# A change to a kernel

A Trainium2 kernel in Tile for eight cores. Each change is traced through the code before it is run; then its result is given, and at the end why.

## The inputs

From the reference program:

~~~python
D_MODEL = 1024
BATCH = 1
SEQ = 2048
DEPTH = 1
MIX_W = D_MODEL
POOL_W = MIX_W // 2
POOL_GROUPS = 4
POOL_GC = POOL_W // POOL_GROUPS
POOL_WINDOWS = (2, 4, 8, 16)
RWKV_C = MIX_W - POOL_W
HEAD_N = 64
N_HEAD = RWKV_C // HEAD_N
DECAY_LORA = 64
ICLR_LORA = 64
GATE_LORA = 128
SHIFT_COLS = 3 * RWKV_C + DECAY_LORA + ICLR_LORA + GATE_LORA
IN_COLS = POOL_W + SHIFT_COLS
D_FF = ((8 * D_MODEL // 3 + 255) // 256) * 256
RMS_EPS = 1e-6
GN_EPS = 64e-5
kernel_name = "hybrid_pool_rwkv7_adaln_block"
_drawn_inputs = setup_float32
def setup_float32(seed: int = 0) -> dict:
    key = jax.random.key(0)
    ks = iter(jax.random.split(key, 32))
    f32 = jnp.float32
    nrm = lambda shape, s: jax.random.normal(next(ks), shape, f32) * s
    uni = lambda shape, lo, hi: jax.random.uniform(next(ks), shape, f32, lo, hi)
    L, D, C = DEPTH, D_MODEL, RWKV_C
    return {
        "x": nrm((BATCH, SEQ, D), 1.0),
        "c": nrm((BATCH, D), 1.0),
        "ada_w": nrm((L, D, 6 * D), D ** -0.5),
        "ada_b": nrm((L, 6 * D), 0.02),
        "norm1_g": 1.0 + nrm((L, D), 0.02),
        "w_in": nrm((L, D, IN_COLS), D ** -0.5),
        "mu_shift": uni((L, SHIFT_COLS), 0.05, 0.95),
        "pool_w": nrm((L, POOL_GROUPS, POOL_GC, POOL_GC), POOL_GC ** -0.5),
        "pool_scale": 1.0 + nrm((L, POOL_W), 0.1),
        "w0": uni((L, C), -6.0, -1.0),
        "w_decay_up": nrm((L, DECAY_LORA, C), 0.5 * DECAY_LORA ** -0.5),
        "a0": nrm((L, C), 0.1),
        "w_iclr_up": nrm((L, ICLR_LORA, C), 0.5 * ICLR_LORA ** -0.5),
        "w_gate_up": nrm((L, GATE_LORA, C), GATE_LORA ** -0.5),
        "k_k": 0.85 + nrm((L, C), 0.02),
        "k_a": 1.0 + nrm((L, C), 0.02),
        "r_k": nrm((L, C), 0.1),
        "lnx_w": 1.0 + nrm((L, C), 0.02),
        "lnx_b": nrm((L, C), 0.02),
        "w_out": nrm((L, MIX_W, D), MIX_W ** -0.5),
        "norm2_g": 1.0 + nrm((L, D), 0.02),
        "w_ffn_gu": nrm((L, D, 2 * D_FF), D ** -0.5),
        "w_ffn_down": nrm((L, D_FF, D), D_FF ** -0.5),
        "final_g": 1.0 + nrm((D,), 0.02),
    }
def setup_float32(seed=0):
    import zlib
    import numpy as np
    out = dict(_drawn_inputs(seed))
    spreads = {}
    factors = {'norm1_g': 4.846,
     'w_decay_up': 10.176,
     'a0': 5.698,
     'k_a': 3.525,
     'lnx_w': 200.0,
     'lnx_b': 200.0,
     'norm2_g': 20.513,
     'final_g': 24.374,
     'pool_scale': 6.029,
     'k_k': 64.0}
    for name, (base, spread) in spreads.items():
        noise = np.random.default_rng([zlib.crc32(name.encode()), seed]).standard_normal(out[name].shape)
        drawn = base * np.exp(spread * noise) if base else spread * noise
        out[name] = __import__('jax').numpy.asarray(drawn.astype(out[name].dtype))
    for name, factor in factors.items():
        out[name] = (out[name] * factor).astype(out[name].dtype)
    return out
def setup_inputs():
    return {k: jnp.asarray(v).astype(jnp.bfloat16) for k, v in setup_float32(0).items()}
~~~

## The kernel

This version passes the check below.

~~~python
import ml_dtypes
import numpy as np
import concourse.bass as bass
import concourse.tile as tile
from concourse import mybir
from concourse.libnrt import PhysicalAddress, get_dma_mask_from_physical, logical_to_physical_core_id
BF = mybir.dt.bfloat16
F32 = mybir.dt.float32
AF = mybir.ActivationFunctionType
ALU = mybir.AluOpType
NCORE = 8
GROUPS = [list(range(NCORE))]
D = 1024
KD = 8
T = 2048
NT = T // NCORE
HALO = 16
NX = NT + HALO
POOL_W = 512
RC = 512
NP = 4
NCH = NT // 64
NU = NP * NCH
FF = 2816
NF = FF // 128
FA = 2
FB = 16
WINDOWS = (2, 4, 8, 16)
LAM = float(np.exp(-0.5))
RMS_EPS = 1e-6
GN_EPS = 64e-5
def input_shard_spec():
    return {}
def _bf(a):
    return np.ascontiguousarray(np.asarray(a, np.float32).astype(ml_dtypes.bfloat16))
def _constants():
    ident = np.eye(128)
    blk = np.kron(np.eye(2), np.ones((64, 64)))
    ones = np.ones((128, 128))
    ci = np.concatenate([np.eye(64) - 1.0 / 64] * 2, axis=0)
    r = np.arange(64)
    strict = (r[:, None] < r[None, :]).astype(np.float32)
    incl = (r[:, None] <= r[None, :]).astype(np.float32)
    low = (r[:, None] > r[None, :]).astype(np.float32)
    m = np.concatenate([-0.5 * strict, -0.5 * incl, strict, incl, -0.5 * low], axis=1)
    mask = np.concatenate([m, m], axis=0)
    reset = np.ones((128, NT))
    reset[:, ::64] = 0.0
    eye2 = np.concatenate([np.eye(64)] * 2, axis=0)
    sel = np.kron(np.eye(2), np.ones((64, 1)))
    return _bf(np.concatenate([ident, ones, ci, mask, reset, eye2, sel, blk], axis=1))
def _percore():
    tab = np.zeros((NCORE, 80), np.float32)
    for c in range(NCORE):
        tab[c, 0] = 1.0 if c > 0 else 0.0
        for q in range(7):
            tab[c, 1 + q] = 1.0 if q < c else 0.0
            tab[c, 65 + q] = 0.0 if q < c else 1.0
    return tab
def _poolfix():
    tab = np.zeros((NCORE, 64), np.float32)
    for c in range(NCORE):
        for g, w in enumerate(WINDOWS):
            for t in range(16):
                tab[c, g * 16 + t] = 1.0 / min(c * NT + t + 1, w)
    return tab
def kernel(tc, ins, outs):
    nc = tc.nc
    out = outs[0]
    pid = nc.partition_id()
    V, S, P, G, Q = nc.vector, nc.scalar, nc.tensor, nc.gpsimd, nc.sync
    cst_np = _constants()
    NCST = cst_np.shape[1]
    cst_d = nc.inline_tensor(cst_np, name="cst")
    core_d = nc.inline_tensor(_percore(), name="pcore")
    pfix_d = nc.inline_tensor(_poolfix(), name="pfix")
    x = ins["x"][0]
    ada_w = ins["ada_w"][0]
    w_in = ins["w_in"][0]
    from contextlib import ExitStack
    ctx = ExitStack()
    with ctx:
        cp = ctx.enter_context(tc.sbuf_pool(name="cp", bufs=1))
        ps = ctx.enter_context(tc.psum_pool(name="ps", bufs=1))
        gup = ExitStack()
        wgp = gup.enter_context(tc.sbuf_pool(name="wgp", bufs=1, side="right"))
        def psum(tag, shape, dt=F32):
            return ps.tile(shape, dt, name=tag, tag=tag, bufs={"a": 3, "b": 5}[tag])
        def ct(shape, dt, name):
            return cp.tile(shape, dt, name=name)
        cst = ct([128, NCST], BF, "cst")
        off = [0]
        def cut(n):
            off[0] += n
            return cst[:, off[0] - n:off[0]]
        ident, ones, ci, mask, reset, eye2, sel, blk = cut(128), cut(128), cut(64), cut(320), cut(NT), cut(64), cut(2), cut(128)
        pcore = ct([128, 80], F32, "pcore")
        pfix = ct([128, 64], F32, "pfix")
        par = ct([128, 112], F32, "par")
        xT = ct([128, KD, NT], BF, "xT")
        mixT = ct([128, KD, NT], BF, "mixT")
        gm1 = ct([128, 8], F32, "gm1")
        m2 = ct([128, 4, 8], F32, "m2")
        g2b = ct([128, D], BF, "g2b")
        gm2 = ct([128, 8], F32, "gm2")
        mh = ct([128, 1], F32, "mh")
        w_out = wgp.tile([128, KD, D], BF, name="w_out")
        guA = wgp.tile([128, KD, 2, FA * 128], BF, name="guA")
        zctx = ExitStack()
        zp = zctx.enter_context(tc.sbuf_pool(name="zp", bufs=1))
        def zt(shape, dt, name, bufs=1):
            return zp.tile(shape, dt, name=name, tag=name, bufs=bufs)
        zwctx = ExitStack()
        zwp = zwctx.enter_context(tc.sbuf_pool(name="zw", bufs=1, side="right"))
        def zw(shape, dt, name, bufs=1):
            return zwp.tile(shape, dt, name=name, tag=name, bufs=bufs)
        win = zw([128, KD, POOL_W + 3 * RC + 256], BF, "win")
        sxctx = ExitStack()
        sxp = sxctx.enter_context(tc.sbuf_pool(name="sx", bufs=1, side="right"))
        def sx(shape, dt, name, bufs=1):
            return sxp.tile(shape, dt, name=name, tag=name, bufs=bufs)
        LC = POOL_W + 3 * RC
        xr = sx([128, 2, D], BF, "xr")
        xh = sx([HALO, D], BF, "xh")
        ada = sx([128, 6, D], BF, "ada")
        stc = sx([1, 128], BF, "stc")
        stg = sx([128, 128], BF, "stg")
        adar = ada_w.rearrange("k (j n) -> k j n", j=6)[bass.ds(pid * 128, 128), :, :]
        winr = w_in.rearrange("(k p) n -> p k n", p=128)
        hb = ((pid + 7) % 8) * NT + (NT - HALO)
        S.dma_start(out=cst[:, 0:128], in_=cst_d[:, 0:128])
        Q.dma_start(out=stc[:], in_=ins["c"][:, bass.ds(pid * 128, 128)])
        Q.dma_start(out=ada[:, 0:2, :], in_=adar[:, 0:2, :])
        Q.dma_start(out=xh[:], in_=x[bass.ds(hb, HALO), :])
        for b in range(2):
            Q.dma_start(out=xr[:, b], in_=x[bass.ds(pid * NT + b * 128, 128), :])
        warm = zt([128, 512], BF, "warm")
        V.memset(warm[:], 0.0)
        table = zt([1, 1], F32, "table")
        G.memset(table[:], 0.0)
        S.activation(table[:], table[:], AF.Tanh)
        def warm_up(n, pwm=None):
            pwm = psum("b", [128, 512]) if pwm is None else pwm
            for _ in range(n):
                P.matmul(pwm[:], lhsT=warm[:, 0:128], rhs=warm[:], start=True, stop=True)
        warm_up(9)
        cact = zt([128, 1], BF, "cact")
        cth = zt([128, 1], F32, "cth")
        ptc = psum("b", [128, 8], BF)[:, 0:1]
        P.transpose(ptc, stc[:], ident[0:1, 0:1])
        c_tanh = S.activation(cth[:], ptc, AF.Tanh, scale=0.5)
        V.scalar_tensor_tensor(cact[:], cth[:], 1.0, ptc, ALU.add, ALU.mult)
        row = 0
        prow = {}
        for i, (nm, n) in enumerate((("norm1_g", 8), ("mu_shift", 14), ("w0", 4), ("a0", 4), ("k_k", 4), ("k_a", 4), ("r_k", 4),
                                     ("norm2_g", 8), ("pool_scale", 4), ("lnx_w", 4), ("lnx_b", 4), ("ada_b", 48))):
            prow[nm] = row
            src = ins[nm].rearrange("a (n p) -> (a n) p", p=128)
            (G if i % 2 and n < 48 else Q).dma_start(out=stg[row:row + n, :], in_=src)
            row += n
        npar = row
        G.dma_start(out=pcore[:], in_=core_d[bass.ds(pid, 1), :].broadcast_to([128, 80]))
        wdec = zt([128, 2, RC], BF, "wdec")
        wgt = zt([128, RC], BF, "wgt")
        pw = zt([128, 4, 128], BF, "pw")
        V.memset(wdec[64:128, 0, :], 0.0)
        V.memset(wdec[0:64, 1, :], 0.0)
        Q.dma_start(out=win[:, :, LC:LC + 256], in_=winr[:, :, LC:LC + 256])
        Q.dma_start(out=cst[:, 128:], in_=cst_d[:, 128:])
        Q.dma_start(out=wdec[0:64, 0, :], in_=ins["w_decay_up"][0])
        Q.dma_start(out=wdec[64:128, 1, :], in_=ins["w_iclr_up"][0])
        for c0 in (2 * RC, RC, 3 * RC):
            Q.dma_start(out=win[:, :, c0:c0 + RC], in_=winr[:, :, c0:c0 + RC])
        Q.dma_start(out=ada[:, 2:, :], in_=adar[:, 2:, :])
        Q.dma_start(out=win[:, :, 0:POOL_W], in_=winr[:, :, 0:POOL_W])
        Q.dma_start(out=wgt[:], in_=ins["w_gate_up"][0])
        Q.dma_start(out=pfix[:], in_=pfix_d[bass.ds(pid, 1), :].broadcast_to([128, 64]))
        Q.dma_start(out=pw[:], in_=ins["pool_w"][0].rearrange("g c d -> c g d"))
        gur = ins["w_ffn_gu"][0].rearrange("(k p) (o n) -> p k o n", p=128, o=2)
        def load_gu(dst, f0, f1):
            b = 0 if f0 < FA else FA if f0 < FB else FB
            for o in range(2):
                Q.dma_start(out=dst[:, :, o, (f0 - b) * 128:(f1 - b) * 128], in_=gur[:, :, o, f0 * 128:f1 * 128])
        Q.dma_start(out=w_out[:], in_=ins["w_out"][0].rearrange("(k p) n -> p k n", p=128))
        load_gu(guA, 0, FA)
        def evac(dst, src):
            nc.any.tensor_copy(dst, src)
        V.memset(mh[:], -0.5)
        def mod_local(j0, n, snd):
            pm = psum("b", [128, 32])
            for j in range(n):
                for i in range(8):
                    P.matmul(pm[:, j * 8 + i:j * 8 + i + 1], lhsT=ada[:, j0 + j, i * 128:i * 128 + 128], rhs=cact[:], start=True, stop=True)
            V.tensor_scalar(snd, pm[:, 0:n * 8], 0.5, None, ALU.mult)
        m1s = sx([128, 16], F32, "m1s")
        m1 = sx([128, NCORE, 16], F32, "m1")
        mod_local(0, 2, m1s[:])
        sq = sx([128, D], BF, "sq", 2)
        sqb = sx([128, D], BF, "sq", 2)
        sst = sx([128, 4], F32, "sst")
        V.memset(sst[:, 2:3], 1.0)
        V.memset(sst[:, 3:4], 1.0)
        V.tensor_tensor_reduce(sqb[0:HALO], xh[:], xh[:], 1.0, 0.0, ALU.mult, ALU.add, sst[0:HALO, 2:3])
        S.activation(sq[:], xr[:, 0], AF.Square, accum_out=sst[:, 0:1])
        V.tensor_tensor_reduce(sqb[:], xr[:, 1], xr[:, 1], 1.0, 0.0, ALU.mult, ALU.add, sst[:, 1:2])
        msq = V.tensor_scalar(sst[:, 0:3], sst[:, 0:3], 1.0 / D, RMS_EPS, ALU.mult, ALU.add)
        with tc.collective(replica_groups=GROUPS, shared_outs=[m1[:]], sems=1) as cc:
            inc = cc.remote_dma_broadcast_einops(m1[:], m1s[:], remote_sem=cc.sems[0], repeat="R p f -> S p R f")
            cc.wait_inc(cc.sems[0], inc, acquire=[m1[:]])
        G.tensor_tensor(sst[:, 0:3], sst[:, 0:3], mh[:].broadcast_to([128, 3]), ALU.pow)
        def prm(nm, i):
            return par[:, prow[nm] + i:prow[nm] + i + 1]
        def prms(nm, n=4):
            return par[:, prow[nm]:prow[nm] + n]
        for kk in range(0, KD, 2):
            pt = psum("b", [128, 2, NT], BF)
            for k in (kk, kk + 1):
                for b in range(2):
                    P.transpose(pt[:, k - kk, b * 128:b * 128 + 128], xr[:, b, k * 128:k * 128 + 128], ident)
            S.copy(xT[:, kk:kk + 2, :], pt[:])
        ptp = psum("b", [128, 128], BF)
        P.transpose(ptp[:, 0:npar], stg[0:npar, :], ident[0:npar, 0:npar])
        V.tensor_copy(par[:, 0:npar], ptp[:, 0:npar])
        warm_up(3, psum("a", [128, 512]))
        dgr = sx([128, 3, 128], BF, "dgr")
        for i in (2, 0, 1):
            dg_last = V.tensor_scalar(dgr[:, i], ident, sst[:, i:i + 1], None, ALU.mult)
        ms1 = sx([128, 16], F32, "ms1")
        V.tensor_reduce(ms1[:], m1[:].rearrange("p r f -> p f r"), mybir.AxisListType.X, ALU.add)
        V.tensor_tensor(ms1[:], ms1[:], prms("ada_b", 16), ALU.add)
        V.scalar_tensor_tensor(gm1, ms1[:, 8:16], 1.0, prms("norm1_g", 8), ALU.add, ALU.mult)
        sh1 = ms1
        hT = zt([128, KD, NX], BF, "hT")
        for k in range(KD):
            px = psum("ababab"[k] if k < 6 else "b", [128, 512])
            if k > 5:
                warm_up(1, px)
            P.matmul(px[:, 0:HALO], lhsT=xh[:, k * 128:k * 128 + 128], rhs=dgr[0:HALO, 2, 0:HALO], start=True, stop=True)
            for b in range(2):
                P.matmul(px[:, HALO + b * 128:HALO + b * 128 + 128], lhsT=xr[:, b, k * 128:k * 128 + 128], rhs=dgr[:, b], start=True, stop=True)
            if k % 2:
                S.activation(hT[:, k, :], px[:, 0:NX], AF.Identity, scale=gm1[:, k:k + 1], bias=sh1[:, k:k + 1])
            else:
                V.tensor_scalar(hT[:, k, :], px[:, 0:NX], gm1[:, k:k + 1], sh1[:, k:k + 1], ALU.mult, ALU.add)
            if k % 4 == 3:
                V.tensor_scalar(hT[:, k - 3:k + 1, 0:HALO], hT[:, k - 3:k + 1, 0:HALO], pcore[:, 0:1], None, ALU.mult)
        omm = ct([128, 14], F32, "omm")
        V.tensor_scalar(omm[:], prms("mu_shift", 14), -1.0, 1.0, ALU.mult, ALU.add)
        hw = ct([128, 2, 4], F32, "hw")
        V.tensor_scalar(hw[:, 0], prms("w0"), 0.5, None, ALU.mult)
        V.tensor_scalar(hw[:, 1], prms("a0"), 0.5, None, ALU.mult)
        hka = ct([128, 4], F32, "hka")
        oka = ct([128, 4], F32, "oka")
        V.tensor_scalar(hka[:], prms("k_a"), 0.5, None, ALU.mult)
        V.tensor_scalar(oka[:], prms("k_a"), -0.5, 1.0, ALU.mult, ALU.add)
        warm_up(2, psum("a", [128, 512]))
        def zcols(c0):
            pz = psum("a", [128, 512])
            for k in range(KD):
                P.matmul(pz[:, 0:NT + 1], lhsT=win[:, k, c0:c0 + 128], rhs=hT[:, k, HALO - 1:NX], start=(k == 0), stop=(k == KD - 1))
            return pz
        def shifted(c0, dst):
            i = (c0 - POOL_W) // 128
            pz = zcols(c0)
            t = zt([128, NT], F32, "zs", 2)
            S.activation(t[:], pz[:, 0:NT], AF.Copy, scale=prm("mu_shift", i))
            V.scalar_tensor_tensor(dst, pz[:, 1:NT + 1], omm[:, i:i + 1], t[:], ALU.mult, ALU.add)
        l1 = zt([128, NT], BF, "l1")
        l2 = zt([128, NT], BF, "l2")
        shifted(LC, l1[:])
        S.activation(l1[0:64, :], l1[0:64, :], AF.Tanh)
        H2 = (slice(0, 64), slice(64, 128))
        snd = [zt([128, 2 * 128 + 64 * (g == 0)], BF, f"snd{g}") for g in range(2)]
        QY = zt([128, NP, NCH, 128], BF, "QY")
        GW, GB = ([None] * NP for _ in range(2))
        late, gating, tanhs, ends, pool_end, pe_end = [], [], [], [], [], []
        def ch(ap):
            return ap.rearrange("p (c t) -> p c t", t=64)
        def bc(ap, n=64):
            return ap.unsqueeze(2).broadcast_to([128, ap.shape[1], n])
        kTs, aTs, css, rnbs = [], [], [], []
        for q in range(NP):
            kT = zt([128, NT], BF, f"kT{q}")
            shifted(POOL_W + RC + q * 128, kT[:])
            ksq = zt([128, NT], BF, "ksq", 2)
            S.activation(ksq[:], kT[:], AF.Square, scale=prm("k_k", q))
            pu = psum("b", [128, 512])
            P.matmul(pu[:, 0:NT], lhsT=wdec[:, 0, q * 128:q * 128 + 128], rhs=l1[:], start=True, stop=True)
            P.matmul(pu[:, NT:2 * NT], lhsT=wdec[:, 1, q * 128:q * 128 + 128], rhs=l1[:], start=True, stop=True)
            sg = zt([128, NT], F32, "sg", 2)
            aT = zt([128, NT], BF, f"aT{q}")
            S.activation(sg[:], pu[:, 0:NT], AF.Tanh, bias=hw[:, 0, q:q + 1], scale=0.5)
            S.activation(aT[:], pu[:, NT:2 * NT], AF.Tanh, bias=hw[:, 1, q:q + 1], scale=0.5)
            V.tensor_scalar(sg[:], sg[:], 1.0, None, ALU.add)
            pk = psum("b", [128, 2, 2])
            for b in range(2):
                P.matmul(pk[:, b, :], lhsT=ksq[:, b * 128:b * 128 + 128], rhs=sel, start=True, stop=True)
            rn = zt([128, 2, 2], F32, "rn", 2)
            rnb = zt([128, 2, 2], BF, f"rnb{q}")
            V.tensor_scalar(rn[:], pk[:], 1e-24, None, ALU.max)
            G.tensor_tensor(rnb[:], rn[:], mh[:].unsqueeze(2).broadcast_to([128, 2, 2]), ALU.pow)
            rnbs.append(rnb)
            cs = zt([128, NT], F32, f"cs{q}")
            V.tensor_tensor_scan(cs[:], reset, sg[:], 0.0, ALU.mult, ALU.add)
            kTs.append(kT)
            aTs.append(aT)
            css.append(cs)
        m2s = ct([128, 32], F32, "m2s")
        mod_local(2, 4, m2s[:])
        V.tensor_copy(snd[0][:, 256:288], m2s[:])
        V.tensor_tensor(snd[0][:, 288:320], m2s[:], snd[0][:, 256:288], ALU.subtract)
        sxctx.close()
        exctx = ExitStack()
        exp_ = exctx.enter_context(tc.sbuf_pool(name="ex", bufs=1, side="right"))
        def ex(shape, dt, name, bufs=1):
            return exp_.tile(shape, dt, name=name, tag=name, bufs=bufs)
        def spread(pr, t):
            for b in range(2):
                for i, h in enumerate(H2):
                    P.matmul(pr[h, b * 128:b * 128 + 128], lhsT=t[:, b, i:i + 1].broadcast_to([128, 64]), rhs=ident, start=True, stop=True)
        def pair(q):
            rT = zt([128, NT], BF, "rT", 4)
            vT = zt([128, NT], BF, "vT", 4)
            kT, aT, cs = kTs[q], aTs[q], css[q]
            shifted(POOL_W + q * 128, rT[:])
            csv = ch(cs[:])
            Ep = zt([128, NCH, 66], BF, "Ep", 2)
            Em = zt([128, NT], BF, "Em", 2)
            lamc = zt([128, NCH], F32, "lamc", 2)
            lamn = zt([128, NCH], F32, "lamn", 2)
            G.memset(Ep[:, :, 0:2], 1.0)
            S.activation(Ep[:, :, 2:66], csv, AF.Exp, scale=-0.5 * LAM)
            S.activation(Em[:], cs[:], AF.Exp, scale=0.5 * LAM)
            S.activation(lamc[:], csv[:, :, 63], AF.Exp, scale=-0.5 * LAM)
            kp = zt([128, NT], BF, "kp", 4)
            V.tensor_scalar(kp[:], aT[:], hka[:, q:q + 1], oka[:, q:q + 1], ALU.mult, ALU.add)
            V.tensor_tensor(kp[:], kp[:], kT[:], ALU.mult)
            yield
            shifted(POOL_W + 2 * RC + q * 128, vT[:])
            kkn = zt([128, NT], BF, "kkn", 2)
            pr = psum("b", [128, 512])
            spread(pr, rnbs[q])
            V.scalar_tensor_tensor(kkn[:], kT[:], prm("k_k", q), pr[:, 0:NT], ALU.mult, ALU.mult)
            AR = zt([128, NCH, 128], BF, "AR", 4)
            Bt = zt([128, NT], BF, "Bt", 4)
            Kt = zt([128, NT], BF, "Kt", 4)
            Bh = zt([128, NT], BF, "Bh", 4)
            Kh = zt([128, NT], BF, "Kh", 4)
            V.tensor_tensor(AR[:, :, 0:64], ch(kkn[:]), Ep[:, :, 1:65], ALU.mult)
            V.scalar_tensor_tensor(Bt[:], aT[:], 1.0, kkn[:], ALU.add, ALU.mult)
            V.tensor_tensor(Bt[:], Bt[:], Em[:], ALU.mult)
            V.tensor_tensor(Kt[:], kp[:], Em[:], ALU.mult)
            V.tensor_tensor(AR[:, :, 64:128], ch(rT[:]), Ep[:, :, 2:66], ALU.mult)
            G.tensor_scalar(lamn[:], lamc[:], -0.5, None, ALU.mult)
            G.tensor_tensor(ch(Bh[:]), ch(Bt[:]), bc(lamn[:]), ALU.mult)
            G.tensor_tensor(ch(Kh[:]), ch(Kt[:]), bc(lamc[:]), ALU.mult)
            dg = zt([128, NCH, 64], BF, "dg", 4)
            G.tensor_tensor(dg[:], eye2.unsqueeze(1).broadcast_to([128, NCH, 64]), bc(lamc[:]), ALU.mult)
            yield
            W = ex([128, NCH, 320], BF, "W", 4)
            tk = ex([128, NCH, 320], BF, "tk", 4)
            N = zt([128, NCH, 192], BF, "N", 8)
            for c in range(NCH):
                cl = slice(c * 64, c * 64 + 64)
                pw_ = psum("b", [128, 512])
                for lo, hi, A, B in ((0, 128, Bt[:, cl], AR[:, c, :]), (128, 256, Kt[:, cl], AR[:, c, :]), (256, 320, AR[:, c, 0:64], Bt[:, cl])):
                    for h in H2:
                        P.matmul(pw_[h, lo:hi], lhsT=A[h], rhs=B[h], start=True, stop=True)
                V.tensor_tensor(W[:, c, :], pw_[:, 0:320], mask, ALU.mult)
            pool_end[:] = [G.tensor_tensor(N[:, :, 64:128], W[:, :, 0:64], eye2.unsqueeze(1).broadcast_to([128, NCH, 64]), ALU.add)]
            rkk = zt([128, NT], BF, "rkk", 4)
            G.tensor_tensor(rkk[:], rT[:], kp[:], ALU.mult)
            blk_r = zt([128, 128], BF, "blk_r", 4)
            G.tensor_scalar(blk_r[:], blk, prm("r_k", q), None, ALU.mult)
            yield
            pn = [psum("b", [128, 512]) for _ in range(2)]
            for c in range(NCH):
                o = (c % 2) * 192
                for lo, A, B in ((0, 256, 0), (128, 0, 256)):
                    for h in H2:
                        P.matmul(pn[c // 2][h, o + lo:o + lo + 64], lhsT=W[h, c, A:A + 64], rhs=W[h, c, B:B + 64], start=True, stop=True)
            for g in range(2):
                pv = pn[g][:, 0:384].rearrange("p (c b i) -> p c b i", c=2, b=3)
                nv = N[:, 2 * g:2 * g + 2, :].rearrange("p c (b i) -> p c b i", b=3)
                evac(nv[:, :, 0:3:2, :], pv[:, :, 0:3:2, :])
            yield
            for g in range(2):
                pt = psum("b", [128, 512])
                for c in (2 * g, 2 * g + 1):
                    cl = slice(c * 64, c * 64 + 64)
                    o = (c % 2) * 256
                    for i, (A, B) in enumerate(((vT[:, cl], ci), (Bh[:, cl], eye2), (Kh[:, cl], eye2), (AR[:, c, 0:64], eye2))):
                        for h in H2:
                            P.matmul(pt[h, o + i * 64:o + i * 64 + 64], lhsT=A[h], rhs=B[h], start=True, stop=True)
                evac(tk[:, 2 * g:2 * g + 2, 0:256], pt[:].rearrange("p (c f) -> p c f", c=2))
            if q == 0:
                shifted(LC + 128, l2[:])
                tanhs.append(S.activation(l2[:], l2[:], AF.Tanh, scale=0.5))
                V.tensor_scalar(l2[:], l2[:], 0.5, 0.5, ALU.mult, ALU.add)
            for it in range(5):
                last = it == 4
                N2 = zt([128, NCH, 192], BF, "N", 8)
                for g in range(2):
                    pn = psum("b", [128, 512])
                    for c in (2 * g, 2 * g + 1):
                        o = (c % 2) * 192
                        lo = 64 if last else 0
                        for h in H2:
                            P.matmul(pn[h, o + lo:o + 128], lhsT=N[h, c, 128:192], rhs=N[h, c, lo:128], start=True, stop=True)
                        if not last:
                            for h in H2:
                                P.matmul(pn[h, o + 128:o + 192], lhsT=N[h, c, 0:64], rhs=N[h, c, 128:192], start=True, stop=True)
                    pv = pn[:, 0:384].rearrange("p (c b i) -> p c b i", c=2, b=3)
                    if not last:
                        S.copy(N2[:, 2 * g:2 * g + 2, :].rearrange("p c (b i) -> p c b i", b=3)[:, :, 0:3:2, :], pv[:, :, 0:3:2, :])
                    V.tensor_tensor(N2[:, 2 * g:2 * g + 2, 64:128], pv[:, :, 1, :], N[:, 2 * g:2 * g + 2, 64:128], ALU.add)
                N = N2
                if it == 1:
                    pm = psum("b", [128, 512])
                    for c in range(NCH):
                        for h in H2:
                            P.matmul(pm[h, c * 64:c * 64 + 64], lhsT=W[h, c, 128:192], rhs=tk[h, c, 0:64], start=True, stop=True)
                    evac(tk[:, :, 256:320], pm[:, 0:256].rearrange("p (c f) -> p c f", c=NCH))
                yield
            pu = psum("b", [128, NCH, 128])
            for c in range(NCH):
                for h in H2:
                    P.matmul(pu[h, c, :], lhsT=N[h, c, 64:128], rhs=tk[h, c, 192:320], start=True, stop=True)
            Ub = zt([128, NCH, 128], BF, "Ub", 4)
            evac(Ub[:], pu[:])
            yield
            X = zt([128, 7, 128], BF, f"XG{q}")
            p3 = psum("b", [128, NCH, 128])
            for c in range(NCH):
                s = (c + 3) % 4
                for h in H2:
                    if c == 0:
                        P.matmul(p3[h, s, 0:64], lhsT=tk[h, c, 64:128], rhs=Ub[h, c, 0:64], start=True, stop=True)
                    else:
                        P.matmul(p3[h, s, 0:64], lhsT=Ub[h, c, 0:64], rhs=tk[h, c, 64:128], start=True, stop=True)
                for h in H2:
                    P.matmul(p3[h, s, 64:128], lhsT=tk[h, c, 64:128], rhs=Ub[h, c, 64:128], start=True, stop=False)
                for h in H2:
                    P.matmul(p3[h, s, 64:128], lhsT=tk[h, c, 128:192], rhs=tk[h, c, 0:64], start=False, stop=True)
            p2 = psum("b", [128, 64])
            for h in H2:
                P.matmul(p2[h], lhsT=tk[h, 2, 64:128], rhs=Ub[h, 2, 0:64], start=True, stop=True)
            X2 = zt([128, 64], BF, "X2", 4)
            V.tensor_tensor(X[:, 0:3, 0:64], p3[:, 0:3, 0:64], dg[:, 1:4, :], ALU.add)
            V.tensor_tensor(X[:, 3, 0:64], p3[:, 3, 0:64], dg[:, 0, :], ALU.add)
            V.tensor_tensor(X2[:], p2[:], dg[:, 2, :], ALU.add)
            S.copy(X[:, 0:4, 64:128], p3[:, :, 64:128])
            yield
            px = psum("b", [128, 2, 128])
            for h in H2:
                P.matmul(px[h, 0, :], lhsT=X[h, 0, 0:64], rhs=X[h, 3, :], start=True, stop=True)
            for h in H2:
                P.matmul(px[h, 1, 0:64], lhsT=X2[h], rhs=X[h, 2, 0:64], start=True, stop=True)
            for h in H2:
                P.matmul(px[h, 1, 64:128], lhsT=X[h, 2, 0:64], rhs=X[h, 1, 64:128], start=True, stop=True)
            S.copy(X[:, 4:7:2, 0:64], px[:, :, 0:64])
            V.tensor_tensor(X[:, 4:7:2, 64:128], px[:, :, 64:128], X[:, 0:3:2, 64:128], ALU.add)
            yield
            px = psum("b", [128, 2, 128])
            for h in H2:
                P.matmul(px[h, 0, 0:64], lhsT=X[h, 4, 0:64], rhs=X[h, 6, 0:64], start=True, stop=True)
            for h in H2:
                P.matmul(px[h, 0, 64:128], lhsT=X[h, 6, 0:64], rhs=X[h, 4, 64:128], start=True, stop=True)
            for h in H2:
                pe_end[:] = [P.matmul(px[h, 1, :], lhsT=X[h, 1, 0:64], rhs=X[h, 4, :], start=True, stop=True)]
            o = (q % 2) * 128
            ends[:] = [V.tensor_tensor(snd[q // 2][:, o + 64:o + 128], px[:, 0, 64:128], X[:, 6, 64:128], ALU.add),
                       S.copy(snd[q // 2][:, o:o + 64], px[:, 0, 0:64])]
            S.copy(X[:, 5, 0:64], px[:, 1, 0:64])
            V.tensor_tensor(X[:, 5, 64:128], px[:, 1, 64:128], X[:, 1, 64:128], ALU.add)
            def outputs():
                p4 = psum("b", [128, NCH, 128])
                for c in range(NCH):
                    for h in H2:
                        P.matmul(p4[h, c, 0:64], lhsT=eye2[h], rhs=AR[h, c, 64:128], start=True, stop=False)
                    for h in H2:
                        P.matmul(p4[h, c, 0:64], lhsT=Ub[h, c, 0:64], rhs=W[h, c, 64:128], start=False, stop=True)
                Qs = zt([128, NCH - 1, 64], BF, "Qs", 4)
                evac(Qs[:], p4[:, 1:, 0:64])
                yield
                for c in range(NCH):
                    for h in H2:
                        P.matmul(p4[h, c, 64:128], lhsT=Ub[h, c, 64:128], rhs=W[h, c, 64:128], start=True, stop=False)
                    for h in H2:
                        P.matmul(p4[h, c, 64:128], lhsT=tk[h, c, 0:64], rhs=W[h, c, 192:256], start=False, stop=(c == 0))
                    if c:
                        for h in H2:
                            P.matmul(p4[h, c, 64:128], lhsT=X[h, 2 + c, 64:128], rhs=Qs[h, c - 1, :], start=False, stop=True)
                        for h in H2:
                            P.matmul(p4[h, c, 0:64], lhsT=X[h, 2 + c, 0:64], rhs=Qs[h, c - 1, :], start=True, stop=True)
                    if c < NCH - 1:
                        yield
                evac(QY[:, q], p4[:])
                yield
            late.append(outputs())
            def gates():
                pb = psum("b", [128, 512])
                P.matmul(pb[:, 0:NT], lhsT=wgt[:, q * 128:q * 128 + 128], rhs=l2[:], start=True, stop=True)
                P.matmul(pb[:, NT:2 * NT], lhsT=blk_r[:], rhs=rkk[:], start=True, stop=True)
                gw = zt([128, NT], BF, f"gw{q}")
                gb = zt([128, NT], BF, f"gb{q}")
                GW[q] = gw
                GB[q] = gb
                if q > 1:
                    S.activation(gw[:], pb[:, 0:NT], AF.Copy, scale=prm("lnx_w", q))
                    with tc.issue_after(ends[0].ins):
                        V.tensor_tensor(gb[:], pb[:, NT:2 * NT], vT[:], ALU.mult)
                        V.scalar_tensor_tensor(gb[:], gb[:], prm("lnx_b", q), pb[:, 0:NT], ALU.add, ALU.mult)
                    yield
                gt = zt([128, 2 * NT], BF, "gt", 2)
                S.copy(gt[:], pb[:])
                G.tensor_tensor(gb[:], gt[:, NT:2 * NT], vT[:], ALU.mult)
                G.tensor_scalar(gb[:], gb[:], prm("lnx_b", q), None, ALU.add)
                G.tensor_tensor(gb[:], gb[:], gt[:, 0:NT], ALU.mult)
                G.tensor_scalar(gw[:], gt[:, 0:NT], prm("lnx_w", q), None, ALU.mult)
                yield
            gating.append(gates())
        mb = zt([128, 6, NX], F32, "mb")
        def mixer_z(g):
            pz = psum("a", [128, 512])
            for k in range(KD):
                P.matmul(pz[:, 0:NX], lhsT=win[:, k, g * 128:g * 128 + 128], rhs=hT[:, k, :], start=(k == 0), stop=(k == KD - 1))
            S.copy(mb[:, g], pz[:, 0:NX])
        def mixer_y(g):
            w = WINDOWS[g]
            E = G
            u = s = mb[:, g]
            n, m = 1, 0
            while n < w:
                s2 = mb[:, 4 + m % 2]
                m += 1
                E.tensor_tensor(s2[:, 2 * n - 1:NX], s[:, 2 * n - 1:NX], s[:, n - 1:NX - n], ALU.add)
                s = s2
                n *= 2
            dT = zt([128, NT], BF, "dT", 4)
            hd = zt([128, HALO], F32, "phd", 4)
            E.tensor_tensor(hd[:], s[:, HALO:2 * HALO], pfix[:, g * 16:g * 16 + 16], ALU.mult)
            E.tensor_tensor(dT[:, 0:HALO], hd[:], u[:, HALO:2 * HALO], ALU.subtract)
            if E is V:
                V.scalar_tensor_tensor(dT[:, HALO:], s[:, 2 * HALO:], 1.0 / w, u[:, 2 * HALO:], ALU.mult, ALU.subtract)
            else:
                G.tensor_scalar(s[:, 2 * HALO:], s[:, 2 * HALO:], 1.0 / w, None, ALU.mult)
                G.tensor_tensor(dT[:, HALO:], s[:, 2 * HALO:], u[:, 2 * HALO:], ALU.subtract)
            return dT
        def mixer_o(g, dT):
            py = psum("a", [128, 512])
            P.matmul(py[:, 0:NT], lhsT=pw[:, g, :], rhs=dT[:], start=True, stop=True)
            S.activation(mixT[:, g, :], py[:, 0:NT], AF.Copy, scale=prm("pool_scale", g))
        dTs = {}
        def wide():
            for g in (3, 2, 1, 0):
                mixer_z(g)
                with tc.issue_after(pool_end[0].ins):
                    dTs[g] = mixer_y(g)
                yield
            for g in (3, 2):
                mixer_o(g, dTs[g])
                yield
        def half_out(p, d, i, k, **flags):
            return P.matmul(p[:, i, :], lhsT=w_out[:, k, (d + i) * 128:(d + i) * 128 + 128], rhs=mixT[:, k, :], **flags)
        pos = []
        def pooled():
            pos.extend([psum("a", [128, 2, NT]) for _ in range(3)])
            for k in (3, 2, 1, 0):
                for j in range(3):
                    for i in range(2):
                        half_out(pos[j], 2 * j, i, k, start=(k == 3 and i == 0), stop=False)
                    yield
        def output_of(q):
            g = late[q]
            next(g)
            yield
            for _ in g:
                pass
            if q < 2:
                next(gating[q])
        first = (0, 2, 4, 6)
        todo = [(first[q], q, pair(q)) for q in range(NP)] + [(14, None, wide())]
        rnd = 0
        while todo:
            for item in list(todo):
                at, q, gen = item
                if at <= rnd and next(gen, item) is item:
                    todo.remove(item)
                    if q is not None and q < NP - 1:
                        todo.append((rnd, None, output_of(q)))
            rnd += 1
        gat = [ex([128, NCORE, 2 * 128 + 64 * (g == 0)], BF, f"gat{g}") for g in range(2)]
        with tc.collective(replica_groups=GROUPS, shared_outs=[gat[0][:], gat[1][:]], sems=2) as cc:
            inc = [cc.remote_dma_broadcast_einops(gat[g][:], snd[g][:], remote_sem=cc.sems[g], repeat="R p f -> S p R f") for g in range(2)]
            for g in range(2):
                cc.wait_inc(cc.sems[g], inc[g], acquire=[gat[g][:]])
        gv4 = [gat[g][:, :, 0:256].rearrange("p r (q f) -> p r q f", q=2) for g in range(2)]
        geps = ct([128, 1], F32, "geps")
        V.memset(geps[:], GN_EPS)
        root = ex([128, 1], F32, "root")
        with tc.issue_after(tanhs[-1].ins):
            S.activation(root[:], geps[:], AF.Sqrt)
        pool_half = pooled()
        for _ in range(2):
            next(pool_half)
        with tc.issue_after(pe_end[0].ins):
            for g in (1, 0):
                mixer_o(g, dTs[g])
        next(gating[2])
        next(late[3])
        next(gating[3])
        pY = [psum("b", [128, 2, NT]) for _ in range(2)]
        def carried(g):
            P.matmul(pY[g][:], lhsT=ident, rhs=QY[:, 2 * g:2 * g + 2, :, 64:128], start=True, stop=False)
        carried(0)
        fill = [pool_half] * 2 + [late[3]] * 4 + [pool_half] * 6
        St = [ex([128, 2, 64], BF, f"St{g}") for g in range(2)]
        for r in range(1, NCORE - 1):
            for g in range(2):
                pp = psum("b", [128, 2, 64])
                for q in range(2):
                    for h in H2:
                        hop = P.matmul(pp[h, q, :], lhsT=gv4[g][h, r, q, 0:64], rhs=gv4[g][h, r - 1, q, 64:128], start=True, stop=True)
                last_s = V.tensor_tensor(gv4[g][:, r, :, 64:128], pp[:], gv4[g][:, r, :, 64:128], ALU.add)
                with tc.issue_after(hop.ins):
                    next(fill.pop(0))
        for g in range(2):
            prev = gv4[g][:, bass.ds((pid + 7) % 8, 1), :, 64:128]
            V.tensor_scalar(St[g][:].unsqueeze(1), prev, pcore[:, 0:1], None, ALU.mult)
        m2f = m2[:].rearrange("p j n -> p (j n)")
        with tc.issue_after(last_s.ins):
            V.tensor_reduce(m2f, gat[0][:, :, 256:320].rearrange("p r (l f) -> p f r l", l=2), mybir.AxisListType.XY, ALU.add)
        V.tensor_tensor(m2f, m2f, par[:, prow["ada_b"] + 16:prow["ada_b"] + 48], ALU.add)
        V.scalar_tensor_tensor(gm2, m2[:, 2, :], 1.0, prms("norm2_g", 8), ALU.add, ALU.mult)
        ysq = ex([128, NP, NT], BF, "ysq")
        ygw = []
        vr = ex([128, NP, 2, 2], BF, "vr")
        carried(1)
        for g in range(2):
            py = pY[g]
            for q in (2 * g, 2 * g + 1):
                for h in H2:
                    last_y = P.matmul(py[h, q % 2, :], lhsT=St[g][h, q % 2, :], rhs=QY[h, q, :, 0:64], start=False, stop=(q % 2 == 1))
            S.activation(ysq[:, 2 * g:2 * g + 2, :], py[:], AF.Square)
            pv = psum("b", [128, 2, 2, 2])
            for q in range(2):
                for b in range(2):
                    P.matmul(pv[:, q, b, :], lhsT=ysq[:, 2 * g + q, b * 128:b * 128 + 128], rhs=sel, start=True, stop=True)
            sd = ex([128, 8], F32, f"sd{g}")
            S.activation(sd[:], pv[:].rearrange("p q b h -> p (q b h)"), AF.Sqrt, scale=1.0 / 64, bias=geps[:])
            with nc.allow_low_precision("bf16 row scale"):
                V.reciprocal(vr[:, 2 * g:2 * g + 2].rearrange("p q b h -> p (q b h)"), sd[:])
            for q in (2 * g, 2 * g + 1):
                yg = ex([128, NT], BF, f"yg{q}")
                V.tensor_tensor(yg[:], py[:, q % 2, :], GW[q][:], ALU.mult)
                ygw.append(yg)
        for q in range(NP):
            pr = psum("b", [128, 512])
            spread(pr, vr[:, q])
            t = ex([128, NT], BF, "ytmp", 2)
            V.tensor_tensor(t[:], pr[:, 0:NT], ygw[q][:], ALU.mult)
            V.tensor_tensor(mixT[:, 4 + q, :], t[:], GB[q][:], ALU.add)
        pos.append(psum("b", [128, 2, NT]))
        with tc.issue_after(last_y.ins):
            for _ in pool_half:
                pass
            for k in range(4):
                for i in range(2):
                    half_out(pos[3], 6, i, k, start=(k == 0 and i == 0), stop=False)
        dgb = cp.tile([128, KD, 128], BF, name="dgb")
        for dc in range(KD):
            G.tensor_scalar(dgb[:, dc], ident, m2[:, 3, dc:dc + 1], None, ALU.mult)
        exctx.close()
        zwctx.close()
        zctx.close()
        wop = gup.enter_context(tc.sbuf_pool(name="wo", bufs=1, side="right"))
        guB = wop.tile([128, KD, 2, (FB - FA) * 128], BF, name="guB")
        load_gu(guB, FA, 10)
        load_gu(guB, 10, FB)
        bctx = ExitStack()
        bp = bctx.enter_context(tc.sbuf_pool(name="bp", bufs=1))
        def bt(shape, dt, name, bufs=1):
            return bp.tile(shape, dt, name=name, tag=name, bufs=bufs)
        guC = bt([128, KD, 2, (NF - FB) * 128], BF, "guC")
        load_gu(guC, FB, NF)
        def gu(k, o, f):
            t, f0 = (guA, 0) if f < FA else (guB, FA) if f < FB else (guC, FB)
            return t[:, k, o, (f - f0) * 128:(f - f0) * 128 + 128]
        w_dn = bt([128, NF, D], BF, "w_dn")
        dnr = ins["w_ffn_down"][0].rearrange("(k p) n -> p k n", p=128)
        for f0, f1 in ((0, 6), (6, 12), (12, 17), (17, 22)):
            Q.dma_start(out=w_dn[:, f0:f1, :], in_=dnr[:, f0:f1, :])
        fgb = bt([128, 512], BF, "fgb")
        comb = bt([128, 128], F32, "comb")
        V.tensor_copy(comb[:, 0:64], eye2)
        V.tensor_copy(comb[:, 64:128], eye2)
        for i, h in enumerate(H2):
            Q.dma_start(out=fgb[h], in_=ins["final_g"].rearrange("(a n) -> a n", a=2)[i:i + 1].broadcast_to([64, 512]))
        x1T = bt([128, KD, NT], BF, "x1T")
        h2T = bt([128, KD, NT + 1], BF, "h2T")
        sq2 = bt([128, KD, NT], BF, "sq2")
        V.tensor_copy(h2T[:, :, NT], m2[:, 1, :])
        for k in (4, 5):
            for d in (0, 2):
                for i in range(2):
                    half_out(pos[d // 2], d, i, k, start=False, stop=False)
        for d in range(0, KD, 2):
            for i in range(2):
                for k in range(6 if d < 4 else 4, KD):
                    half_out(pos[d // 2], d, i, k, start=False, stop=(k == KD - 1 and i == 1))
            for dc in (d, d + 1):
                po = pos[d // 2][:, dc % 2, :]
                V.scalar_tensor_tensor(x1T[:, dc, :], po, m2[:, 0, dc:dc + 1], xT[:, dc, :], ALU.mult, ALU.add)
                if dc % 2:
                    V.tensor_scalar(h2T[:, dc, 0:NT], x1T[:, dc, :], gm2[:, dc:dc + 1], None, ALU.mult)
                elif dc % 4 == 0:
                    G.tensor_scalar(h2T[:, dc, 0:NT], x1T[:, dc, :], gm2[:, dc:dc + 1], None, ALU.mult)
                else:
                    S.activation(h2T[:, dc, 0:NT], x1T[:, dc, :], AF.Copy, scale=gm2[:, dc:dc + 1])
                S.activation(sq2[:, dc, :], x1T[:, dc, :], AF.Square)
        act = bt([128, NF, NT], BF, "act")
        prods = []
        def ffn_mm(f):
            pgt, pup = psum("b", [128, 512]), psum("a", [128, 512])
            for o, p in enumerate((pgt, pup)):
                for k in range(KD):
                    P.matmul(p[:, 0:NT + 1], lhsT=gu(k, o, f), rhs=h2T[:, k, :], start=(k == 0), stop=(k == KD - 1))
            prods.append((pgt, pup))
        ffn_mm(0)
        pss = psum("b", [128, 2])
        for b in range(2):
            for k in range(KD):
                P.matmul(pss[:, b:b + 1], lhsT=sq2[:, k, b * 128:b * 128 + 128], rhs=ones[:, 0:1], start=(k == 0), stop=(k == KD - 1))
        ms2 = bt([128, 2], F32, "ms2")
        rsb = bt([128, 2, 2], BF, "rsb")
        rs2 = bt([128, NT], F32, "rs2")
        V.tensor_scalar(ms2[:], pss[:], 1.0 / D, RMS_EPS, ALU.mult, ALU.add)
        G.tensor_tensor(ms2[:], ms2[:], mh[:].broadcast_to([128, 2]), ALU.pow)
        V.tensor_copy(rsb[:, 0], ms2[:])
        V.tensor_tensor(rsb[:, 1], ms2[:], rsb[:, 0], ALU.subtract)
        ffn_mm(1)
        pr = psum("b", [128, 512])
        for b in range(2):
            for i in range(2):
                P.matmul(pr[:, b * 128:b * 128 + 128], lhsT=rsb[:, i, b:b + 1].broadcast_to([128, 128]), rhs=ident, start=(i == 0), stop=(i == 1))
        V.tensor_copy(rs2[:], pr[:, 0:NT])
        ffn_mm(2)
        for f in range(NF):
            if f >= 3:
                ffn_mm(f)
            pgt, pup = prods.pop(0)
            sg = bt([128, NT], BF, "sg", 2)
            tg = bt([128, NT], F32, "tg", 2)
            tu = bt([128, NT], F32, "tu", 2)
            bs = bt([128, 2], F32, "bs", 2)
            V.tensor_copy(bs[:, 0:1], pgt[:, NT:NT + 1])
            V.tensor_copy(bs[:, 1:2], pup[:, NT:NT + 1])
            V.tensor_tensor(tg[:], pgt[:, 0:NT], rs2[:], ALU.mult)
            S.activation(sg[:], tg[:], AF.Silu, bias=bs[:, 0:1])
            V.tensor_tensor(tu[:], pup[:, 0:NT], rs2[:], ALU.mult)
            V.scalar_tensor_tensor(act[:, f, :], tu[:], bs[:, 1:2], sg[:], ALU.add, ALU.mult)
            if f == 2:
                for hf in range(2):
                    pg = psum("b", [128, 512])
                    for d in range(4):
                        dc = hf * 4 + d
                        P.matmul(pg[:, d * 128:d * 128 + 128], lhsT=ones, rhs=dgb[:, dc], start=True, stop=True)
                    S.copy(g2b[:, hf * 512:hf * 512 + 512], pg[:])
            for i in range(max(0, f - 2), f + 1 if f == NF - 1 else f - 1):
                V.tensor_tensor(w_dn[:, i, :], w_dn[:, i, :], g2b[:], ALU.mult)
        gup.close()
        ob = bt([128, 4, 512], BF, "ob")
        with tc.sbuf_pool(name="fin", bufs=1, side="right") as fp:
            ov = out[0].rearrange("(r b p) (h d) -> b h p r d", b=4, p=64, h=2)
            for b in range(4):
                tok = slice(b * 64, b * 64 + 64)
                fin = fp.tile([128, NCORE - 1, 512], BF, name=f"fin{b}")
                py = psum("b", [128, 512])
                for f in range(NF):
                    for n, h in enumerate(H2):
                        P.matmul(py[h], lhsT=act[:, f, tok], rhs=w_dn[:, f, n * 512:n * 512 + 512], start=(f == 0), stop=False)
                for d in range(4):
                    for n, h in enumerate(H2):
                        P.matmul(py[h, d * 128:d * 128 + 128], lhsT=x1T[:, n * 4 + d, tok], rhs=ident, start=False, stop=(d == 3))
                junk = bt([128, 512], BF, "junk", 2)
                ssf = bt([128, 3], F32, "ssf", 2)
                tmp = bt([128, 512], F32, "tmp", 2)
                S.activation(junk[:], py[:], AF.Square, accum_out=ssf[:, 0:1])
                V.tensor_tensor(tmp[:], py[:], fgb[:], ALU.mult)
                pc = psum("a", [128, 2])
                P.matmul(pc[:, 0:1], lhsT=comb[:], rhs=ssf[:, 0:1], start=True, stop=True)
                V.tensor_scalar(ssf[:, 1:2], pc[:, 0:1], 1.0 / D, RMS_EPS, ALU.mult, ALU.add)
                G.tensor_tensor(ssf[:, 2:3], ssf[:, 1:2], mh[:, 0:1], ALU.pow)
                V.tensor_scalar(ob[:, b, 0:256], tmp[:, 0:256], ssf[:, 2:3], None, ALU.mult)
                S.activation(ob[:, b, 256:512], tmp[:, 256:512], AF.Copy, scale=ssf[:, 2:3])
                with tc.collective(replica_groups=GROUPS, shared_outs=[fin[:]], sems=2, stream=f"out{b}") as cc:
                    for arm in tc.SwitchCoreId([mybir.EngineType.Pool, mybir.EngineType.SP], n=128):
                        rank = arm.logical % NCORE
                        first = arm.logical - rank
                        def phys(r):
                            return logical_to_physical_core_id(first + r, arm.node_id_4)
                        def mask(r):
                            return get_dma_mask_from_physical(phys(r), phys(0))
                        def near(r):
                            return int(mask(r).bit_count() == 16)
                        if rank:
                            to = PhysicalAddress.from_phys(phys(0), node_id=arm.node_id_4)
                            cc.remote_dma(fin[:, rank - 1, :], ob[:, b, :], remote_sem=cc.sems[near(rank)], pid=to.pnc, routing_id=to.rid, dma_engine_mask=mask(rank))
                        else:
                            cc.wait_entry_barrier(synchronizes=[fin[:]])
                            for n, h in enumerate(H2):
                                Q.dma_start(out=ov[b, n, :, 0], in_=ob[h, b, :])
                            for side in (1, 0):
                                rs = [r for r in range(1, NCORE) if near(r) == side]
                                cc.wait_inc(cc.sems[side], sum(mask(r).bit_count() for r in rs), acquire=[fin[:, r - 1, :] for r in rs])
                                while rs:
                                    n = next(i for i in range(1, len(rs) + 1) if i == len(rs) or rs[i] != rs[0] + i)
                                    r, rs = rs[0], rs[n:]
                                    for i, h in enumerate(H2):
                                        Q.dma_start(out=ov[b, i, :, r:r + n], in_=fin[h, r - 1:r - 1 + n, :])
        bctx.close()
~~~

## The check

Each version is built for the chip and then run in the instruction-level simulator with its race detector on. The run must end, and the outputs must be finite and agree with the reference within bounds. A version can fail by a data race, a semaphore race, a deadlock, NaN or inf, wrong values, a read of memory that it has not written, or a refusal by the build. The simulator fills memory that was never written with NaN and refuses most reads of bytes that still belong to an earlier tile. Tile gives a tile its slot at its first write; tiles of one tag take their slots in the order in which the code first writes them, while other ready work may be reordered; a deadlock over slots is found when the kernel is built. The race detector takes semaphore waits and drains, with what follows from them, as order. Queue order serves between TensorE's matmuls and transposes, except in the row-tile case below; on another engine it does not order a compute instruction's write after an earlier compute instruction's read, whatever the distance. It also counts as data races, when nothing orders them, two engines on one PSUM bank and 32-partition quadrant, reads included; two matmuls from different row tiles of one tiling mode into one bank and quadrant; and two Pool instructions in which different Q7 cores both read or both write the same 16 partitions, the cores being counted from each operand's start partition. A wait on an engine's compute instruction covers its earlier compute instructions. Most reads of SBUF or PSUM bytes last written under another tensor's name are refused, padding included.

## Change 1, to the kernel above

~~~diff
--- before.py
+++ after.py
@@ -520,7 +520,7 @@
                 G.tensor_scalar(gw[:], gt[:, 0:NT], prm("lnx_w", q), None, ALU.mult)
                 yield
             gating.append(gates())
-        mb = zt([128, 6, NX], F32, "mb")
+        mb = zt([128, 8, NX], F32, "mb")
         def mixer_z(g):
             pz = psum("a", [128, 512])
             for k in range(KD):
@@ -528,11 +528,11 @@
             S.copy(mb[:, g], pz[:, 0:NX])
         def mixer_y(g):
             w = WINDOWS[g]
-            E = G
+            E = G if g > 1 else V
             u = s = mb[:, g]
             n, m = 1, 0
             while n < w:
-                s2 = mb[:, 4 + m % 2]
+                s2 = mb[:, 4 + 2 * (g > 1) + m % 2]
                 m += 1
                 E.tensor_tensor(s2[:, 2 * n - 1:NX], s[:, 2 * n - 1:NX], s[:, n - 1:NX - n], ALU.add)
                 s = s2
@@ -555,8 +555,9 @@
         def wide():
             for g in (3, 2, 1, 0):
                 mixer_z(g)
-                with tc.issue_after(pool_end[0].ins):
-                    dTs[g] = mixer_y(g)
+                if g > 1:
+                    with tc.issue_after(pool_end[0].ins):
+                        dTs[g] = mixer_y(g)
                 yield
             for g in (3, 2):
                 mixer_o(g, dTs[g])
@@ -602,19 +603,22 @@
         with tc.issue_after(tanhs[-1].ins):
             S.activation(root[:], geps[:], AF.Sqrt)
         pool_half = pooled()
-        for _ in range(2):
-            next(pool_half)
-        with tc.issue_after(pe_end[0].ins):
+        with tc.issue_after(ends[0].ins):
             for g in (1, 0):
-                mixer_o(g, dTs[g])
+                dTs[g] = mixer_y(g)
         next(gating[2])
         next(late[3])
         next(gating[3])
+        with tc.issue_after(pe_end[0].ins):
+            for _ in range(6):
+                next(pool_half)
+        for g in (1, 0):
+            mixer_o(g, dTs[g])
         pY = [psum("b", [128, 2, NT]) for _ in range(2)]
         def carried(g):
             P.matmul(pY[g][:], lhsT=ident, rhs=QY[:, 2 * g:2 * g + 2, :, 64:128], start=True, stop=False)
         carried(0)
-        fill = [pool_half] * 2 + [late[3]] * 4 + [pool_half] * 6
+        fill = [late[3]] * 4 + [pool_half] * 6
         St = [ex([128, 2, 64], BF, f"St{g}") for g in range(2)]
         for r in range(1, NCORE - 1):
             for g in range(2):
@@ -624,7 +628,8 @@
                         hop = P.matmul(pp[h, q, :], lhsT=gv4[g][h, r, q, 0:64], rhs=gv4[g][h, r - 1, q, 64:128], start=True, stop=True)
                 last_s = V.tensor_tensor(gv4[g][:, r, :, 64:128], pp[:], gv4[g][:, r, :, 64:128], ALU.add)
                 with tc.issue_after(hop.ins):
-                    next(fill.pop(0))
+                    if fill:
+                        next(fill.pop(0))
         for g in range(2):
             prev = gv4[g][:, bass.ds((pid + 7) % 8, 1), :, 64:128]
             V.tensor_scalar(St[g][:].unsqueeze(1), prev, pcore[:, 0:1], None, ALU.mult)
~~~

### Trace

1. The hunks.
 (a) `mb` grows from 6 to 8 rows of NX = 272 fp32.
 (b) `mixer_y` takes V for g = 0, 1; scratch rows become 4, 5 for g < 2 and 6, 7 for g > 1.
 (c) `wide()` calls `mixer_y` only for g = 3, 2.
 (d) `mixer_y` for g = 1, 0 moves after the collective, behind `ends[0]`; `pool_half` is advanced six times instead of two before `mixer_o` for 1, 0. PSUM tag "a" is touched.
 (e) `fill` loses its two leading `pool_half` entries: 10 items.
 (f) The pop from `fill` is guarded.

2. Space for hunk (a). The growth is 2·272·4 = 2176 bytes. Is the peak still under about 208 KiB?
 Small tiles are rounded to 32 bytes.
 - `cp`: about 16,064.
 - `wgp`: 16,384 + 8,192 = 24,576.
 - `win`: 8·2304·2 = 36,864.
 - `zp`: up to `cs` 29,344; `rT` through `kkn` 9,408; `AR`, `Bt`, `Kt`, `Bh`, `Kh`, `dg` 14,336; `N` 12,288; `rkk`, `blk_r`, `Ub` 7,168; `XG`, `X2`, `Qs` 9,216; `gw`, `gb`, `gt` 6,144; `mb` 8,704; `dT`, `phd` 2,304. Together 98,912.
 - `ex`: `W` and `tk` 20,480; `gat` 9,216; the rest 5,760. Together 35,456.
 The total is 211,872, which leaves about 1,000 bytes against the roughly 208 KiB that the Trainium skill's SBUF page calls usable. Tight, but the sum fits.

3. Scratch indices for hunk (b). g = 3 (w = 16): m = 0..3 gives rows 6, 7, 6, 7. g = 2 (w = 8): rows 6, 7, 6. g = 1 (w = 4): rows 4, 5. g = 0 (w = 2): row 4. All lie within 0..7, and the `mb[:, g]` rows 0..3 are untouched by scratch.
 Is each read element written? For g = 1, the first add writes row 4 from column 1; the second reads `s[:, 3:NX]` and `s[:, 1:NX-2]`, and writes row 5 from column 3. The final reads start at column 16. No unwritten byte is read.

4. Operands of the V branch. `V.scalar_tensor_tensor(dT[:, HALO:], s[:, 2 * HALO:], 1.0 / w, u[:, 2 * HALO:], ALU.mult, ALU.subtract)` has widths 240, 240, 240, all in SBUF from partition 0, so both inputs start in one quadrant. It computes s/w − u, the same as the Pool branch. `pfix` was loaded by DMA long before. Legal and equal in value.

5. Does `issue_after(ends[0].ins)` order the right engine? `ends[0]` is the `V.tensor_tensor` into `snd[1]` of q = 3, a Vector instruction, and the new adds for g = 1, 0 are on V. `mb[:, g]` for g = 1, 0 was written by `S.copy` in `mixer_z`, which `wide()` still runs for all four. `dT` and `phd` have 4 buffers and four first writes: no reuse.
 `wide()` uses `dTs[3]` and `dTs[2]`, both present. The later `mixer_o(g, dTs[g])` for 1, 0 finds its keys, since the `mixer_y` loop precedes it. Python order is sound.

6. Generator counts. `pooled()` yields 4·3 = 12 times. The new code takes 6, then 6 from `fill`; the later drain ends it. `late[3]` yields once after `Qs`, three times for c = 0..2, and once after `evac(QY...)`: five. `next(late[3])` plus 4 from `fill` equals five. The hop loop makes 6·2 = 12 trips, and the guard covers the last two. No StopIteration.

7. PSUM tag "a" for hunk (d). `bufs={"a": 3, "b": 5}[tag]` gives three slots. `pos.extend([psum("a", [128, 2, NT]) for _ in range(3)])` makes three tiles, each taking its slot at its first write. Which are written by six steps?
 Step 1: k = 3, j = 0 writes `pos[0]`. Step 2: j = 1, `pos[1]`. Step 3: j = 2, `pos[2]`. Steps 4 to 6: k = 2, the same three.
 So all three "a" slots belong to `pos` before `mixer_o(1, ...)` runs `py = psum("a", [128, 512])` and its first matmul.
 In the earlier form two steps wrote only `pos[0]` and `pos[1]`; the two `py` tiles passed through the third slot, and `pos[2]` was first written later from `fill`.

8. Can any `pos` slot be freed before `py` of g = 1 needs one? A release depends on all accessors. `pos[0]` receives k = 1 from `pooled()` (steps 7 onward), then k = 4 to 7, and is last read by `V.scalar_tensor_tensor(x1T[:, dc, :], po, ...)`. `pos[1]` and `pos[2]` have the same form.
 The k = 1 matmul reads `mixT[:, 1, :]`, written only by the `S.activation` in `mixer_o(1, ...)`, which reads `py`.
 So `py` waits for the release of a `pos` tile, that release waits for the k = 1 matmul, and that matmul waits for `mixT[:, 1, :]`, which waits for `py`. The cycle is closed.

9. Could reordering break the cycle? First writes within one tag follow code order: `pos[0]`, `pos[1]`, `pos[2]`, `py` (g = 1), `py` (g = 0). `py` cannot overtake `pos[2]`. The `issue_after(pe_end[0].ins)` block only adds edges on the PE and removes none. Tag "b" cannot lend a slot. The cycle holds on every schedule.

10. Remaining place: with the Pool's two chains on rows 6, 7 and the Vector's on rows 4, 5, the two engines write disjoint rows, and Tile tracks those dependencies. No second fault was found there.

11. Weighing. The space margin is narrow but positive by the sum, and values and generator counts are consistent. The slot cycle on tag "a" is certain and is met while the kernel is being built, before any simulation. The forecast is a deadlock over PSUM slots, with `py` of g = 1 waiting for a fourth "a" slot.

Verdict before the run: it deadlocks (chance of passing: 3 in 100).

### Result

The version deadlocked.

~~~text
concourse.bass_interp.DeadlockException: Deadlock detected!
Tile a_2178 (needed by I-2179, InstMatmult from kernel.py::552) is waiting for a slot of tag 'a' (without tag= or offset=, a tile's tag is its name) of pool 'ps' (bufs=3); all of that tag's slots are held by a_2163, a_2164, a_2165.
If the tiles on a line above must be live at the same time, raise bufs= for their tag or give some of them another tag.
Core 0, ins I-2180, InstActivation from kernel.py::553 deadlocked waiting for instruction I-2179, InstMatmult from kernel.py::552 to complete in instruction I-2180
Core 0, ins I-2182, InstMatmult from kernel.py::552 deadlocked waiting for instruction I-2179, InstMatmult from kernel.py::552 to start in instruction I-2182
Core 0, ins I-2183, InstActivation from kernel.py::553 deadlocked waiting for instruction I-2182, InstMatmult from kernel.py::552 to complete in instruction I-2183
Core 0, ins I-2248, InstMatmult from kernel.py::566 deadlocked waiting for instruction I-2180, InstActivation from kernel.py::553 to complete in instruction I-2248
Core 0, ins I-2249, InstMatmult from kernel.py::566 deadlocked waiting for instruction I-2180, InstActivation from kernel.py::553 to complete in instruction I-2249
Core 0, ins I-2249, InstMatmult from kernel.py::566 deadlocked waiting for instruction I-2248, InstMatmult from kernel.py::566 to start in instruction I-2249
Core 0, ins I-2257, InstMatmult from kernel.py::566 deadlocked waiting for instruction I-
~~~

## Trying a fix

Steps 7 and 8 found this fault. In the message, `a_2163`, `a_2164` and `a_2165` are the three `pos` tiles, and `a_2178` is `py` of g = 1. Lines 566 are `half_out` matmuls waiting on the `mixer_o` activation I-2180. These two `py` tiles need a slot outside tag "a".

~~~diff
--- before.py
+++ after.py
@@ -548,6 +548,6 @@
                 G.tensor_tensor(dT[:, HALO:], s[:, 2 * HALO:], u[:, 2 * HALO:], ALU.subtract)
             return dT
-        def mixer_o(g, dT):
-            py = psum("a", [128, 512])
+        def mixer_o(g, dT, tag="a"):
+            py = psum(tag, [128, 512])
             P.matmul(py[:, 0:NT], lhsT=pw[:, g, :], rhs=dT[:], start=True, stop=True)
             S.activation(mixT[:, g, :], py[:, 0:NT], AF.Copy, scale=prm("pool_scale", g))
@@ -614,5 +614,5 @@
                 next(pool_half)
         for g in (1, 0):
-            mixer_o(g, dTs[g])
+            mixer_o(g, dTs[g], "b")
         pY = [psum("b", [128, 2, NT]) for _ in range(2)]
         def carried(g):
~~~

The two late `py` tiles now rotate through tag "b". Their releases need only the `mixT` activations, which do not depend on `pos`, so the cycle opens and all six early steps stay. Beside them, tag "b" holds the `p4` of `late[3]` for long, then `pY[0]`; five slots suffice. The risks are a hidden order problem in "b" and the SBUF total of 211,872 bytes, which had not been proved by a finished build. Chance of passing: 87 in 100.

The patched version passed the check.

The run confirms that moving the two late `py` tiles to tag "b" cures the deadlock with all six early steps kept, and that the 8-row `mb` builds; the patched version was not run on a chip. "need a slot outside tag "a"" is too strong: `mixer_o` for 1, 0 between the second and third `pool_half` steps could also use "a", with four of the six steps then behind it. The patch spends two turns of tag "b".

## Why change 1 failed

Tiles of one tag take slots in the order of their first writes in the code, and each slot is held until the last access to its tile; the page's account of the check gives the order, and the message lists the holders.

Before the change only two `pool_half` steps preceded `mixer_o`. The third slot served both `py` tiles, and `pos[2]` was first written later from `fill`. The build stopped during ordering, so no program existed.

The trace in hindsight. Steps 7 and 8 decided it, and both hold; step 9 rightly rules out an escape by reordering.

The recounts hold as well: 12 yields of `pooled()`, 5 of `late[3]`, 12 trips against 10 `fill` items, and 211,872 bytes in step 2. That space margin was the one tight doubt, and the patched version keeps the 8-row `mb` and passes, so it fits. The scratch rows and the Vector branch of steps 3 to 5 stand in the patched version unchanged. No step rested on lines left out.

To carry over. When a change moves first writes of long-lived tiles ahead of another tile of the same tag, count the tag's slots at that point. If all are held, check that at least one holder can be released without the result of the tile that is waiting.
